# A change to a kernel

A Trainium2 kernel in raw Bass. Each change is traced through the code before it is run; then its result is given, and at the end why.

## The inputs

From the reference program:

~~~python
D_MODEL = 1024
BATCH = 1
SEQ = 256
DEPTH = 2
CTX_LEN = 256
GRID_W = 64
HEAD_DIM = 64
N_HEADS_A = 8
N_KV_A = 2
N_HEADS_B = 8
N_KV_B = 2
WINDOW = 128
BLOCK = 128
D_FF = -(-8 * D_MODEL // (3 * 256)) * 256
ROPE_THETA = 10000.0
NORM_EPS = 1e-6
NEG_INF = -1e30
Q_A = N_HEADS_A * HEAD_DIM
KV_A = N_KV_A * HEAD_DIM
Q_B = N_HEADS_B * HEAD_DIM
KV_B = N_KV_B * HEAD_DIM
IN_SIZES = (Q_A, KV_A, KV_A, Q_B, KV_B, KV_B, D_MODEL, D_MODEL)
IN_COLS = Q_A + 2 * KV_A + Q_B + 2 * KV_B + 2 * D_MODEL
ROPE_THETA_2 = 500000.0
ROPE_DIM = 16
Q_BLOCK = 128
DSA_HEADS = 8
DSA_HEAD_DIM = 64
DSA_NOPE_DIM = DSA_HEAD_DIM - ROPE_DIM
DSA_KV_RANK = 128
DSA_V_DIM = 64
IDX_HEADS = 4
IDX_DIM = 64
INDEX_TOPK = 256
SB_HEADS = 8
SB_HEAD_DIM = 64
ML_HEADS = 4
ML_HEAD_DIM = 128
ML_CHUNK = 64
ML_CONV = 4
N_BRANCHES = 3
BRANCH_WIDTH = 512
DSA_Q_WIDTH = DSA_HEADS * DSA_HEAD_DIM
SB_WIDTH = SB_HEADS * SB_HEAD_DIM
ML_WIDTH = ML_HEADS * ML_HEAD_DIM
W_IN_COLS = sum(IN_WIDTHS)
def setup_inputs(seed=0):
    out = dict(first_inputs(seed))
    for name, value in second_inputs(seed + 1).items():
        if name != "x":
            out[name + "_2"] = value
    return out
def setup_inputs(seed=0):
    import zlib
    import numpy as np
    out = dict(_drawn_inputs(seed))
    spreads = {}
    factors = {'b_ada': 3.24,
     'norm1_g': 8.0,
     'norm2_g': 4.394,
     'q_norm_g': 8.0,
     'k_norm_g': 8.0,
     'sink_a': 8.0,
     'dsa_kv_norm_w_2': 8.0,
     'ml_i_bias_2': 200.0,
     'ml_norm_w_2': 8.0,
     'norm_w_2': 3.034,
     'final_norm_w_2': 22.52}
    for name, (base, spread) in spreads.items():
        noise = np.random.default_rng([zlib.crc32(name.encode()), seed]).standard_normal(out[name].shape)
        drawn = base * np.exp(spread * noise) if base else spread * noise
        out[name] = __import__('jax').numpy.asarray(drawn.astype(out[name].dtype))
    for name, factor in factors.items():
        out[name] = (out[name] * factor).astype(out[name].dtype)
    return out
~~~

## The kernel

This version passes the check below. Parts that the changes do not touch are left out, as marked.

~~~python
from contextlib import ExitStack
from itertools import chain
import concourse.bass as bass
from concourse import mybir
P = 128
D = 1024
KT = D // P
SEQ = 256
ALLT = 512
HD = 64
NH = 8
FF = 2816
# ... lines 13 to 18 left out
BLK = 8
# ... lines 20 to 22 left out
N_LAYERS = 2
ADA_EARLY = 4
LAG = (1, 2)
ODD = 48
# ... lines 27 to 32 stand in the diff
ACTF = mybir.ActivationFunctionType
AX = mybir.AxisListType
W2 = dict(dq=512, ckv=128, kr=16, iq=256, ik=64, iw=4, dz=512, sq=512, sk=512, sv=512, sz=512,
          mqk=1024, mv=512, mi=4, mf=4, mo=512, mz=512, mg=3072)
# ... lines 37 to 40 left out
VEC = dict(c=16, b_ada=96, g1=16, g2=16, gf=8, qg=2, kg=2, sink=16, nw=16, kvw=2, conv=64,
# ... lines 42 to 47 left out
    return out, at
CONST_AT, CONST_N = offsets(CONST)
CONST2_AT, CONST2_N = offsets(CONST2)
VEC_AT, VEC_N = offsets(VEC)
# ... lines 52 to 58 stand in the diff
class Order:
    def __init__(self, plain, total, source=None):
        self.stream_plain, self.total = sorted(plain), total
        self.stream_split = [n for n in range(total) if n not in plain]
# ... lines 63 to 66 left out
        self.kept = []
        self.released, self.split_no, self.splits, self.lo_engine = set(), {}, [], {}
        self.pool_share, self.hold = (0, 1), False
        self.sweeps, self.left_at, self.block_of, self.sweep_of = 0, {}, {}, {}
# ... lines 71 to 73 left out
    def step(self, *name):
        self.steps.append(name)
    def fill(self, blocks):
        for _ in range(blocks):
# ... lines 78 to 88 left out
    def prepare(self, most=None):
        if self.hold and not most or self.draft:
            return
        while self.next_split < self.total and most != 0:
            n = self.next_split
            if n not in self.plain:
                ahead = sum(m >= self.left for m in self.splits[-PAIRS:])
                if ahead >= PAIRS or n >= self.loaded or n > self.left + PAIRS and any(
                        m not in self.released for m in range(self.left, n)):
                    return
                i = len(self.splits)
                e = "pool" if i % self.pool_share[1] < self.pool_share[0] else "dve"
                self.lo_count[e] += 1
                self.split_no[n], self.lo_engine[n], self.lo_no[n] = i, e, self.lo_count[e]
                self.splits.append(n)
                self.step("split", n)
                most = most and most - 1
                self.released.add(n)
                self.reload()
            elif n >= self.left + SLOTS - 1 and n not in self.released:
                return
            self.next_split += 1
# ... lines 111 to 129 left out
    def linear(self, stage, layer, j, evac=None, last=False):
        blocks = BLOCKS[stage]
        for k in range(blocks):
            self.use(self.at // BLK)
            self.block_of[stage, layer, j, k] = self.at
            self.at += 1
            if k == blocks - 1:
                self.sweeps += 1
                self.sweep_of[stage, layer, j] = self.sweeps
            self.step("lin", stage, layer, j, k)
            if k == blocks - 1:
                self.hold = self.hold or last
                self.swept(self.sweeps)
                if evac:
                    evac(j)
            yield
    def together(self, tiles, evac=None):
        if not self.kept:
            self.reserve(len(tiles))
        slots = list(self.kept)
        for k in range(BLK):
            for slot, (stage, layer, j) in zip(slots, tiles):
                self.split_by_now(slot)
                self.block_of[stage, layer, j, k] = slot * BLK + k
                if k == BLK - 1:
                    self.sweeps += 1
                    self.sweep_of[stage, layer, j] = self.sweeps
                self.step("lin", stage, layer, j, k)
                if k == BLK - 1:
                    self.kept.pop(0)
                    self.swept(self.sweeps)
                    if evac:
                        evac(j)
                yield
    def token(self, stage, layer, tiles, width):
        start = self.at
        for t0 in range(0, tiles, 2):
            self.at = start
            for k in range(KT):
# ... lines 169 to 171 left out
                last = t0 + 2 == tiles and self.at % BLK == 0 or k == KT - 1
# ... lines 173 to 207 left out
    def run(self, steps):
        for _ in steps:
            pass
def order_of_work(plain, total):
    return walk(Order(plain, total, walk(Order(plain, total)).source))
def walk(o):
    o.reload()
    def norm_sums(m, k):
        if k > 1:
            o.step("sqsum", m, k - 1)
        o.step("sq", m, k)
    def some(pieces, n):
        for _ in range(n):
            next(pieces, None)
    def norm_root(m, pieces=iter(())):
        if ADA_AT.get(m):
            o.reserve(2 if m[0] == "n1" else 3)
# ... lines 225 to 232 stand in the diff
        for k in tiles:
            o.step("norm", m, k)
            if k > tiles[0]:
                o.step("normlo", m, k - 1)
            some(pieces, ADA_FILL[2])
        o.step("normlo", m, tiles[-1])
        for _ in pieces:
            pass
        if tiles[-1] == KT - 1:
            o.hold = False
            o.prepare()
    def chunks(*which):
        return chain.from_iterable(o.ada(c) for c in which)
# ... lines 246 to 251 left out
    def first(l):
        last = l == N_LAYERS - 1
        n = SEQ if last else ALLT
        if l:
            pieces = chunks(*ADA_AT["n1", l])
# ... lines 257 to 260 left out
        else:
# ... lines 262 to 264 left out
            pieces = chunks(3, 1)
# ... lines 266 to 275 left out
        def queries():
            pieces = [o.ada(c) for c in ADA_AT.get(("Q", l), ())]
# ... lines 278 to 292 left out
        def fill():
            pieces = [o.ada(c, False) for c in ADA_AT["G", l]]
# ... lines 295 to 328 left out
        for half in range(2):
# ... lines 330 to 344 left out
        for j in range(KT):
            def evac(j):
# ... lines 347 to 351 left out
        pieces = chunks(*ADA_AT["n2", l])
        norm_root(("n2", l), pieces)
        norm_tiles(("n2", l), range(KT), pieces)
        after = ("n1", 1) if not last else ("nf", 0)
        for half in range(2):
            if not half:
                o.run(o.together([("FG", l, 0), ("FU", l, 0), ("FG", l, 1)]))
                o.collect()
                if not last:
                    for part in range(2):
                        o.step("gs", 1, 0, part)
                o.run(o.linear("FU", l, 1))
            for j in range(0 if half else 2, FC):
                o.run(o.linear("FG", l, FC * half + j))
                o.run(o.linear("FU", l, FC * half + j))
# ... lines 367 to 387 stand in the diff
        o.step("hscale", "hc", l, 0)
        o.fill(8)
        o.step("totok", l, 0)
        o.step("totok", l, 1)
        for j in (1, 4, 5, 2, 6, 7, 8, 9):
            o.step("rope", "X", l, j)
            o.fill(8)
        o.rest()
        o.run(o.token("SV", l, 2, 512))
# ... lines 397 to 422 left out
        def pipeline(stages, count, fills, picking=False):
# ... lines 424 to 478 left out
        for j in range(KT):
            if j + 1 < KT:
                o.step("gate3", l, j + 1)
            for g in range(3):
                o.run(o.linear("BR", l, 3 * j + g))
                if g == 1:
                    o.step("mix2", l, j)
            o.step("mix3", l, j)
            o.step("mix3lo", l, j)
        after = ("nw", 1) if l == 0 else ("fw", 0)
# ... lines 489 to 496 stand in the diff
    first_norm = ("n1", 0)
    for k in range(KT):
        norm_sums(first_norm, k)
    o.run(o.ada(2))
    o.step("sqsum", first_norm, KT - 1)
    o.step("mean", first_norm)
    o.run(o.ada(0))
    o.reserve(3, {2: 2})
    o.step("bcast", first_norm)
    o.collect()
# ... lines 507 to 514 stand in the diff
    for k in range(KT):
        o.step("norm", ("fw", 0), k)
    return o
def numbered(steps):
    count, number = {}, {}
    for s in steps:
        count[s[0]] = count.get(s[0], 0) + 1
        number[s] = count[s[0]]
    return number
# ... lines 524 to 530 stand in the diff
        if s[0] == "tok" and s[4] == KT - 1:
            for t in (s[3], s[3] + 1):
                count["act"] += 1
                number[s[1], s[2], t] = ("drained_act", count["act"])
    return number
def psum_banks(steps):
    turns = dict(acc=0, lgt=0, trp=0)
    few, held, bank = False, set(), {}
    def turn(of):
        banks = dict(acc=[0, 1] if few else [0, 1, 2, 3, 4], lgt=[2, 3, 4], trp=[5, 6])[of]
# ... lines 541 to 546 left out
        kind = s[0]
        if kind in ("few", "many"):
# ... lines 549 to 559 left out
        elif kind in ("score", "latent", "read", "centre"):
            bank[s] = turn("lgt")
        elif kind in ("stick", "stay"):
            bank[s] = (turn("lgt"), turn("lgt"))
        elif kind in ("adac", "rope", "totok", "absorb", "turn2", "blend", "gcol"):
# ... lines 565 to 578 left out
        self.engine, self.sems, self.reached = engine, sems, {}
    def wait_ge(self, name, value):
        if self.reached.get(name, 0) < value:
            self.engine.wait_ge(self.sems[name], value)
            self.reached[name] = value
SEMAPHORES = """
in_vec in_x in_ctx in_ident in_cst2 in_cst in_uk in_uv out_written
hi lo_pool lo_dve tile drained_act drained_dve
fixed silu_zero silu col nsink
ada adacopy adac mod gs
sq sqsum mean var pow root bcast scaled norm_hi normlo hscale
rope_pe rope_sin rope
S masked_max sink_max sunk exp sunk_exp even turn turned_act turned_dve PV delivered_act delivered_dve
# ... lines 592 to 598 stand in the diff
weigh_b weigh weigh_w weigh_exp weigh_e weighed read read_out centre centred remember
parts_hi parts gate3 mixed2 mixed3 mix3_hi mix3
dve_own act_own block2
""".split()
def build(nc, plain, stream, consts, consts2, vectors, uk, uv, x_in, ctx_in, out):
    work = order_of_work(plain, stream.shape[0])
    steps = work.steps
    no = numbered(steps)
    drained = drains(steps)
    bank_of = psum_banks(steps)
    with ExitStack() as ctx:
        def sb(name, shape, dtype=F32, scope=ctx):
            return scope.enter_context(nc.sbuf_tensor(name, shape, dtype))
        S = {name: ctx.enter_context(nc.semaphore(name)) for name in SEMAPHORES}
# ... lines 613 to 620 left out
        gfw, col, gcol = (small[:, 32 + 8 * i:40 + 8 * i] for i in range(3))
# ... lines 622 to 629 left out
        banks = [ctx.enter_context(nc.psum_tensor(f"bank{i}", [P, 512], F32)) for i in range(8)]
        ones = sb("ones", [P, P])
        square_sum = sb("square_sum", [P, ALLT])
        xc = sb("xc", [P, KT, ALLT])
# ... lines 634 to 649 left out
        for l in range(N_LAYERS):
# ... lines 651 to 666 left out
            ffn.close()
        block1.close()
        block2 = ExitStack()
# ... lines 670 to 672 left out
        sq2 = [sb(f"sq2_{i}", [P, SEQ], scope=block2) for i in range(2)]
        hsq2 = sb("hsq2", [P, SEQ], scope=block2)
        ubuf = sq2
        hh2, hl2 = (sb(f"h2_{i}", [P, KT, SEQ], F32R, scope=block2) for i in range(2))
# ... lines 677 to 689 stand in the diff
            prob2[l] = [sb(f"prob2{l}_{i}", [P, 384], scope=attn) for i in range(4)]
            probT2[l] = [sb(f"probT2{l}_{i}", [P, 384], scope=attn) for i in range(2)]
            attn.close()
            B[l] = [sb(f"B{i}_{l}", [P, 12, SEQ], F32R, scope=merge) for i in range(2)]
            merge.close()
            scope.close()
        block2.close()
        C = xc[:, :, SEQ:ALLT]
        def vector(name, i, n=1):
            return vec[:, VEC_AT[name] + i:VEC_AT[name] + i + n]
# ... lines 700 to 746 left out
        def out_of(l, b, t, g, odd):
            src = banks[7].rearrange("p (i o t) -> p o i t", o=2, t=P)[head(g), odd, :, :]
# ... lines 749 to 757 left out
        def tensor_program():
# ... lines 759 to 766 left out
            def moving(stage, l, j, k):
                n = tokens(stage, l)
                if stage in ("K", "Q", "G"):
                    pe.wait_ge("normlo", no["normlo", ("n1", l), k])
# ... lines 771 to 777 left out
                    return M[l][0][:, k, :], M[l][1][:, k, :]
                if stage in ("FG", "FU"):
                    pe.wait_ge("normlo", no["normlo", ("n2", l), k])
                    return hh[l][:, k, 0:n], hl[l][:, k, 0:n]
# ... lines 782 to 787 stand in the diff
                    return B[l][0][:, 4 * (2 - g) + k, :], B[l][1][:, 4 * (2 - g) + k, :]
                if stage == "O2":
                    pe.wait_ge("mix3", no["mix3lo", l, k])
                else:
                    pe.wait_ge("normlo", no["normlo", ("nw", l), k])
                return hh2[:, k, :], hl2[:, k, :]
            for step in steps:
                kind, key = step[0], step[1:]
                if kind == "lin":
# ... lines 797 to 804 left out
                    if k == BLOCKS[stage] - 1:
                        ins.then_inc(S["tile"], 1)
                        freed[b] = drained[stage, l, j]
                elif kind == "tok":
# ... lines 809 to 813 left out
                    src = (hh[l], hl[l]) if stage == "V" else (hh2, hl2)
# ... lines 815 to 818 left out
                    pe.wait_ge("normlo", no["normlo", m, k])
# ... lines 820 to 825 left out
                    if k == KT - 1:
                        for i, b in enumerate(pair):
                            freed[b] = drained[stage, l, t0 + i]
# ... lines 829 to 853 left out
                elif kind == "mean":
                    m = key[0]
                    n, mean, g = normed(m)
# ... lines 857 to 862 left out
                    else:
                        pe.wait_ge("sqsum", no["sqsum", m, KT - 1])
                    for t in range(n // P):
                        ins = mm(banks[b][:, t * g:(t + 1) * g], squares(m)[:, t * P:(t + 1) * P], mean, start=True, stop=True)
                    ins.then_inc(S["mean"], 1)
                elif kind == "bcast":
                    m = key[0]
                    n, _, g = normed(m)
# ... lines 871 to 873 left out
                    pe.wait_ge("root", no["mean", m])
# ... lines 875 to 878 left out
                    ins.then_inc(S["bcast"], 1)
# ... lines 880 to 888 left out
                elif kind == "rope":
                    name, l, j = key
                    x, n, rot, _, _ = rope_of(*key)
# ... lines 892 to 901 left out
                    else:
                        pe.wait_ge(*drained[name, l, j])
# ... lines 904 to 916 left out
                elif kind == "turn":
                    l, i, b_, t, j = key
                    _, w = keys_of(t)
# ... lines 920 to 928 left out
                elif kind == "PV":
# ... lines 930 to 936 left out
                    pe.wait_ge(*drained["V", l, 3])
# ... lines 938 to 948 left out
                elif kind == "totok":
# ... lines 950 to 955 left out
                    else:
                        pe.wait_ge(*drained["X", l, 3])
# ... lines 958 to 961 left out
                elif kind == "score":
# ... lines 963 to 966 left out
                    pe.wait_ge("rope", no["rope", "X", l, 1])
                    pe.wait_ge("rope", no["rope", "X", l, 4 + hd // 2])
# ... lines 969 to 971 left out
                elif kind == "stick":
                    l, p = key
                    for i in range(2):
# ... lines 975 to 978 left out
                        pe.wait_ge(*drained["SQ", l, p])
                        pe.wait_ge(*drained["SK", l, p])
# ... lines 981 to 990 left out
                        mm(banks[b][:, 0:384], const("upper"), e[:, 0:384], start=True, stop=False)
                        mm(banks[b][:, 128:256], ones[:, :], e[:, 256:384], start=False, stop=True).then_inc(S["stay"], 1)
                        freed[b] = ("stayed", 2 * no[step] - 1 + i)
                elif kind == "stuck":
# ... lines 995 to 1000 stand in the diff
                        pe.wait_ge("stick_a", 2 * no[step] - 1 + i)
                        mm(banks[7][head(i), 0:256], SV[l][:, 0, head(hd)], a[:, 0:256], start=True, stop=False)
                        mm(banks[7][head(i), P:256], SV[l][:, 1, head(hd)], a[:, 256:384],
                           start=False, stop=True).then_inc(S["stuck"], 1)
                    freed[7] = ("stuck_out", no[step])
                elif kind == "absorb":
# ... lines 1007 to 1010 left out
                    pe.wait_ge("rope", no["rope", "X", l, 6 + hd // 2])
# ... lines 1012 to 1015 left out
                elif kind == "latent":
                    l, hd = key
                    b, a, half = bank_of[step], lat[hd % 2], head(hd % 2)
# ... lines 1019 to 1021 left out
                    pe.wait_ge("rope", no["rope", "X", l, 2])
# ... lines 1023 to 1085 left out
                elif kind == "read":
# ... lines 1087 to 1090 left out
                    pe.wait_ge(*drained["MV", l, 1])
# ... lines 1092 to 1105 left out
        def scalar_program():
# ... lines 1107 to 1115 left out
            for step in steps:
                kind, key = step[0], step[1:]
                if kind == "split":
# ... lines 1119 to 1121 left out
                    if i >= PAIRS:
                        act.wait_ge("tile", work.left_at[work.splits[i - PAIRS]])
                    do(high[:, i % PAIRS, :], raw[:, slot % SLOTS, :], ACTF.Copy).then_inc(S["hi"], 1)
                elif kind == "lin" and key[3] == BLOCKS[key[0]] - 1 and DRAIN[key[0]] == "act":
                    stage, l, j, _ = key
                    n = tokens(stage, l)
                    src = banks[bank_of["lin", stage, l, j]][:, 0:n]
                    act.wait_ge("tile", work.sweep_of[stage, l, j])
                    if stage == "FG":
# ... lines 1131 to 1133 left out
                        ins = do(gt[l][j % 2][:, 0:n], src, ACTF.Silu)
                    elif stage == "CV":
                        if 8 * l + j >= 2:
                            act.wait_ge("conv", 8 * l + j - 1)
                        ins = do(ubuf[j % 2][:, 0:n], src, ACTF.Copy)
                    elif stage == "Q":
                        ins = do(Q[l][:, j, :], src, ACTF.Copy, scale=0.125 if j < 4 else 1.0)
                    elif stage == "K":
# ... lines 1142 to 1149 stand in the diff
                        ins = do(DQS[l][:, 4 + j, :], src, ACTF.Copy, scale=0.125)
                    elif stage == "SK":
                        ins = do(X[l][:, 6 + j, :], src, ACTF.Copy)
                    elif stage == "Z":
                        ins = do(Z[l][:, j, :], src, ACTF.Copy)
                    elif stage == "MO":
                        ins = do(DQS[l][:, 8 + j, :], src, ACTF.Copy)
                    else:
                        ins = do(MG[l][:, j, :], src, ACTF.Copy)
                    ins.then_inc(S["drained_act"], 1)
                elif kind == "tok" and key[3] == KT - 1:
                    stage, l, t0, k = key
                    act.wait_ge("tile", work.sweep_of[stage, l, t0, k])
                    for i, b in enumerate(bank_of["tok", stage, l, t0]):
                        if stage == "V":
                            do(V[l][:, t0 + i, :], banks[b][:, 0:256], ACTF.Copy).then_inc(S["drained_act"], 1)
                        else:
                            do((SV if stage == "SV" else MV)[l][:, t0 + i, :], banks[b][:, 0:512],
                               ACTF.Copy).then_inc(S["drained_act"], 1)
                elif kind == "adacopy":
# ... lines 1170 to 1173 left out
                    do(ada_part[:, :], banks[bank_of["ada", c]][:, :], ACTF.Copy).then_inc(S["adacopy"], 1)
                elif kind == "sq":
# ... lines 1176 to 1178 left out
                    if name[0] == "h":
                        if no["mean", m] > 1:
                            act.wait_ge("mean", no["mean", m] - 1)
                        if name == "hk":
                            act.wait_ge(*drained["K", l, 1])
                        elif name == "hc":
                            act.wait_ge(*drained["X", l, 0])
                        elif name[:2] == "hm":
                            act.wait_ge("centred", no["centre", l, int(name[2:])])
                        else:
                            act.wait_ge(*drained["Q", l, int(name[2:])])
# ... lines 1190 to 1194 left out
                    elif name == "n2":
                        act.wait_ge(*drained["O", l, k])
                    elif name in ("n1", "nf"):
                        act.wait_ge(*drained["FD", 0 if name == "n1" else 1, KT + k])
                    else:
                        act.wait_ge(*drained["O2", 0 if name == "nw" else 1, k])
                    if k == 0:
                        if no["mean", m] > 1:
                            act.wait_ge("mean", no["mean", m] - 1)
                        dst = square_sum
                    else:
                        if k > 2:
                            act.wait_ge("sqsum", no["sqsum", m, k - 2])
                        dst = (sq if name[:2] in ("n1", "n2", "nf") else sq2)[k % 2]
                    if name == "nf":
                        do(dst[:, 0:SEQ], xc[:, k, 0:SEQ], ACTF.Square)
# ... lines 1211 to 1216 stand in the diff
                    if step == ("norm", ("n1", 0), 5):
                        nc.scalar.dma_start(cst[:, :], consts).then_inc(S["in_cst"], 16)
                        nc.scalar.dma_start(cst2[:, P:], consts2[:, P:]).then_inc(S["in_cst2"], 16)
                    n = normed(m)[0]
                    t = tmp[k % 2]
                    if name in ("n1", "n2"):
                        which = 0 if name == "n1" else 1
                        if name == "n2":
                            act.wait_ge("tile", work.sweep_of["PB", l, KT - 1])
                        elif l:
                            act.wait_ge("tile", work.sweep_of["FU", l - 1, FT - 1])
# ... lines 1228 to 1233 left out
                    elif name == "nw":
                        if l:
                            act.wait_ge("tile", work.sweep_of["O2", l - 1, KT - 1])
                        act.wait_ge("scaled", no[step])
                        do(hh2[:, k, :], t[:, 0:n], ACTF.Copy).then_inc(S["norm_hi"], 1)
# ... lines 1239 to 1254 left out
                elif kind == "turn":
                    l, i, b_, t, j = key
                    _, w = keys_of(t)
# ... lines 1258 to 1260 left out
                    do(probT[l][2 * (i % LAG[l])][:, 0:w], banks[bank_of[step][0]][:, 0:w], ACTF.Copy).then_inc(S["turned_act"], 1)
                elif kind == "deliver":
                    l, b_, t = key
                    act.wait_ge("PV", 8 * no[step])
                    for odd in range(2):
                        src, dst = out_of(l, b_, t, 0, odd)
                        ins = do(dst, src, ACTF.Copy)
                    ins.then_inc(S["delivered_act"], 1)
                elif kind == "hm":
# ... lines 1270 to 1273 left out
                    act.wait_ge("tile", work.sweep_of["G", l, 15])
                    do(hh[l][:, j, 0:n], Q[l][:, j, :], ACTF.Copy).then_inc(S["hm_hi"], 1)
                elif kind == "sig":
                    l, i = key
                    act.wait_ge(*drained["G", l, i])
                    do(G[l][:, i, :], G[l][:, i, :], ACTF.Sigmoid).then_inc(S["sig"], 1)
                elif kind == "mix":
                    l, j = key
                    act.wait_ge("mixed", no[step])
                    do(M[l][0][:, j, :], G[l][:, j, :], ACTF.Copy).then_inc(S["mix_hi"], 1)
                elif kind == "lin" and key[0] == "FU" and key[3] == KT - 1:
                    stage, l, j, _ = key
                    if j == FC:
                        act.wait_ge("tile", work.sweep_of["FD", l, KT - 1])
                    act.wait_ge(*drained["FU", l, j])
                    do(hid[l][0][:, j % FC, :], gt[l][j % 2][:, :], ACTF.Copy).then_inc(S["hid_hi"], 1)
                elif kind == "block2":
                    act.wait_ge("tile", work.sweep_of["FD", 1, 2 * KT - 1])
                    act.wait_ge("scaled", norm_no(("nw", 0), KT - 1))
# ... lines 1293 to 1295 left out
                elif kind == "totok":
                    l, i = key
                    act.wait_ge("totok", no[step])
                    do(hxt[l][:, i, :], banks[bank_of[step]][:, 0:SEQ], ACTF.Copy).then_inc(S["totoked"], 1)
                elif kind == "score":
# ... lines 1301 to 1305 left out
                    do(prob2[l][hd][:, 0:w], banks[bank_of[step]][:, 0:w], ACTF.Relu).then_inc(S["relu"], 1)
# ... lines 1307 to 1368 left out
                elif kind == "weigh":
# ... lines 1370 to 1377 left out
                    do(em[:, 0:SEQ], b[:, SEQ:512], ACTF.Exp, scale=-1.0).then_inc(S["weigh_e"], 1)
                elif kind == "parts":
# ... lines 1380 to 1386 left out
                    do(B[l][0][:, c, :], Z[l][:, c, :], ACTF.Copy).then_inc(S["parts_hi"], 1)
                elif kind == "gate3":
                    l, j = key
                    t = MG[l].rearrange("p (g j) t -> p g j t", j=KT)[:, :, j, :]
                    act.wait_ge(*drained["MG", l, 16 + j])
                    do(t, t, ACTF.Sigmoid).then_inc(S["gate3"], 1)
                elif kind == "mix3":
                    l, j = key
                    act.wait_ge("mixed3", no[step])
                    act.wait_ge("tile", work.sweep_of["MG", l, 23])
                    do(hh2[:, j, :], MG[l][:, j, :], ACTF.Copy).then_inc(S["mix3_hi"], 1)
            act.wait_ge("scaled", norm_no(("fw", 0), KT - 1))
            nc.scalar.dma_start(out, xc[:, :, 0:SEQ]).then_inc(S["out_written"], 16)
            act.wait_ge("out_written", 16)
        def gpsimd_program():
# ... lines 1402 to 1404 left out
            for step in steps:
                kind, key = step[0], step[1:]
                if kind == "split" and work.lo_engine[key[0]] == "pool":
# ... lines 1408 to 1410 left out
                    tt(low[:, i % PAIRS, :], raw[:, slot % SLOTS, :], high[:, i % PAIRS, :].bitcast(F32),
                       ALU.subtract).then_inc(S["lo_pool"], 1)
                elif kind == "mean":
                    m = key[0]
                    n, _, g = normed(m)
# ... lines 1416 to 1419 left out
                elif kind == "fold":
                    f = few[no["mean", key[0]] % 2]
                    pool.wait_ge("var2", 1)
                    tt(f[:, 10:12], f[:, 2:4], halves[:, 0:2], ALU.pow).then_inc(S["pow2"], 1)
                elif kind == "gate_out":
# ... lines 1425 to 1428 left out
                    tt(Z[l][:, 8:12, :], Z[l][:, 8:12, :], DQS[l][:, 0:4, :], ALU.mult).then_inc(S["dsa_pool"], 1)
                    tt(Z[l][:, 4:8, :], Z[l][:, 4:8, :], DQS[l][:, 4:8, :], ALU.mult).then_inc(S["sb_pool"], 1)
        def sync_program():
            sp = Queue(nc.sync, S)
            nc.sync.dma_start(xc[:, :, 0:SEQ], x_in).then_inc(S["in_x"], 16)
            nc.sync.dma_start(xc[:, :, SEQ:ALLT], ctx_in).then_inc(S["in_ctx"], 16)
            for n in range(stream.shape[0]):
                before = n - SLOTS
                if before >= 0:
                    if before in work.split_no:
                        sp.wait_ge(*split_done(before))
                    else:
                        sp.wait_ge("ada", work.ada_slots[before])
                nc.sync.dma_start(raw[:, n % SLOTS, :], stream[work.source[n]]).then_inc(S[f"slot{n % SLOTS}"], 16)
        def vector_program():
            dve = Queue(nc.vector, S)
            tt = nc.vector.tensor_tensor
            stt = nc.vector.scalar_tensor_tensor
# ... lines 1447 to 1458 left out
            tt(gfw[:, :], vector("gf", 0, KT), vector("nw", 0, KT), ALU.mult).then_inc(S["gfw"], 1)
            ts(small_sink[:, :], vector("sink", 0, 16), -1.0, None, ALU.mult).then_inc(S["nsink"], 1)
            for step in steps:
                kind, key = step[0], step[1:]
                if kind == "split" and work.lo_engine[key[0]] == "dve":
                    slot = key[0]
                    i = work.split_no[slot]
# ... lines 1466 to 1472 stand in the diff
                    if DRAIN[stage] == "dve":
                        dve.wait_ge("tile", work.sweep_of[stage, l, j])
                    if stage in ("PA", "PB"):
                        i = 0 if stage == "PA" else 1
                        dve.wait_ge("sig", no["sig", l, 8 * i + j])
                        g = G[l][:, 8 * i + j, :]
                        tt(g, ps[:, 0:n], g, ALU.mult).then_inc(S["drained_dve"], 1)
                    elif stage in ("O", "FD"):
# ... lines 1481 to 1487 left out
                        ins.then_inc(S["drained_dve"], 1)
                    elif stage == "FU":
                        t = gt[l][j % 2][:, :]
                        dve.wait_ge(*drained["FG", l, j])
                        tt(t, ps[:, 0:n], t, ALU.mult).then_inc(S["drained_dve"], 1)
                        dve.wait_ge(*drained["FU", l, j])
                        dve.wait_ge("hid_hi", FT * l + j + 1)
                        tt(hid[l][1][:, j % FC, :], t, hid[l][0][:, j % FC, :].bitcast(F32), ALU.subtract).then_inc(S["hid"], 1)
                    elif stage == "BR":
# ... lines 1497 to 1499 left out
                        tt(t, ps[:, 0:n], t, ALU.mult).then_inc(S["drained_dve"], 1)
                    elif stage == "O2":
                        dve.wait_ge("kept", KT)
                        tt(xc[:, j, 0:n], ps[:, 0:n], xc[:, j, 0:n], ALU.add).then_inc(S["drained_dve"], 1)
                    elif stage == "CV":
                        u = ubuf[j % 2]
                        w = [vector("conv", 32 * l + 8 * i + j) for i in range(4)]
                        dve.wait_ge(*drained["CV", l, j])
# ... lines 1508 to 1522 left out
                elif kind == "gs":
                    l, which, half = key
# ... lines 1525 to 1529 left out
                elif kind == "sqsum":
# ... lines 1531 to 1534 left out
                    if k > 1:
                        dve.wait_ge("sqsum", no["sqsum", m, k - 1])
                    tt(square_sum[:, 0:n], square_sum[:, 0:n], s[:, 0:n], ALU.add).then_inc(S["sqsum"], 1)
                elif kind == "mean":
                    m = key[0]
                    n, _, g = normed(m)
                    w, f = n // P * g, few[no[step] % 2]
                    ms, r = f[:, 0:w], f[:, 8:8 + w]
                    dve.wait_ge("mean", no[step])
                    if no[step] > 2:
                        dve.wait_ge("bcast", no[step] - 2)
                    ts(ms, banks[bank_of["norm", m]][:, 0:w], EPS, None, ALU.add).then_inc(S["var"], 1)
                    dve.wait_ge("pow", no[step])
                    own += 1
                    stt(out=ms, in0=ms, scalar=-0.5, in1=r, op0=ALU.mult, op1=ALU.mult).then_inc(S["dve_own"], 1)
# ... lines 1550 to 1559 left out
                elif kind == "fold":
# ... lines 1561 to 1565 left out
                    tt(ms, banks[bank_of["norm", m]][:, 2:4], first, ALU.mult).then_inc(S["dve_own"], 1)
# ... lines 1567 to 1570 left out
                    ts(ms, ms, EPS, None, ALU.add).then_inc(S["var2"], 1)
                    dve.wait_ge("pow2", 1)
                    own += 1
                    stt(out=ms, in0=ms, scalar=-0.5, in1=r, op0=ALU.mult, op1=ALU.mult).then_inc(S["dve_own"], 1)
# ... lines 1575 to 1579 left out
                    stt(out=r, in0=ms, scalar=1.5, in1=r, op0=ALU.add, op1=ALU.mult).then_inc(S["dve_own"], 1)
                    dve.wait_ge("dve_own", own)
                    tt(r, r, first, ALU.mult).then_inc(S["root"], 1)
                elif kind == "norm":
                    m, k = key
# ... lines 1585 to 1594 stand in the diff
                        if k >= 2:
                            dve.wait_ge("normlo", no["normlo", m, k - 2])
                    if name in ("n1", "n2"):
                        which = 0 if name == "n1" else 1
                        dve.wait_ge("gs", no["gs", l, which, k // 4])
                        for s in range(n // SEQ):
                            c = slice(s * SEQ, (s + 1) * SEQ)
                            ins = stt(out=t[:, c], in0=xc[:, k, c], scalar=gs[:, l, which, k, s:s + 1], in1=rs[:, c],
# ... lines 1603 to 1609 left out
                elif kind == "keep":
                    k = key[0]
                    dve.wait_ge("scaled", norm_no(("nw", 0), KT - 1))
                    stt(out=xc[:, k, 0:SEQ], in0=xc[:, k, 0:SEQ], scalar=vector("gf", k), in1=banks[7][:, 0:SEQ],
                        op0=ALU.mult, op1=ALU.mult).then_inc(S["kept"], 1)
                elif kind == "normlo":
# ... lines 1616 to 1622 left out
                    if name == "nw":
                        tt(hl2[:, k, :], t[:, 0:n], hh2[:, k, :].bitcast(F32), ALU.subtract).then_inc(S["normlo"], 1)
                    else:
# ... lines 1626 to 1630 left out
                        ins.then_inc(S["normlo"], 1)
                elif kind == "hscale":
# ... lines 1633 to 1636 left out
                    dve.wait_ge("bcast", no["bcast", m])
                    stt(out=x, in0=x, scalar=g, in1=banks[bank_of["norm", m]][:, 0:n],
                        op0=ALU.mult, op1=ALU.mult).then_inc(S["hscale"], 1)
                elif kind == "rope":
                    x, n, _, cos, sin = rope_of(*key)
                    dve.wait_ge(*(("in_cst2", 16) if key[0] == "X" else ("in_cst", 16)))
# ... lines 1643 to 1652 left out
                elif kind == "S":
# ... lines 1654 to 1667 left out
                    if b_ == 0:
# ... lines 1669 to 1674 left out
                        tt(st[:, 4:6], st[:, 0:2], small_sink[:, of_sink], ALU.subtract).then_inc(S["sunk"], 1)
# ... lines 1676 to 1690 left out
                elif kind == "turn":
                    l, i, b_, t, j = key
                    _, w = keys_of(t)
# ... lines 1694 to 1697 left out
                elif kind == "deliver":
                    l, b_, t = key
                    dve.wait_ge("PV", 8 * no[step])
                    for odd in range(2):
                        src, dst = out_of(l, b_, t, 1, odd)
# ... lines 1703 to 1914 left out
def weight_stream(np, i):
# ... lines 1916 to 1945 left out
        for half in range(2):
# ... lines 1947 to 1955 left out
    def second(l):
        w = i["w_in_2"][l]
        at, _ = offsets(W2)
# ... lines 1959 to 2069 left out
~~~

## The check

Each version is built for the chip and then run in the instruction-level simulator with its race detector on. The run must end, and the outputs must be finite and agree with the reference within bounds. A version can fail by a data race, a semaphore race, a deadlock, NaN or inf, wrong values, a read of memory that it has not written, or a refusal by the build. The simulator fills memory that was never written with NaN and refuses most reads of bytes that still belong to an earlier tile.

## Change 1, to the kernel above

~~~diff
--- before.py
+++ after.py
@@ -27,6 +27,7 @@
 ADA_AT = {("n1", 0): (), ("Q", 0): (4, 5), ("G", 0): (6, 7, 8, 9, 10, 11), ("n2", 0): (12, 13, 14, 15),
           ("n1", 1): (16, 17, 18, 19), ("G", 1): (20, 21), ("n2", 1): (22, 23)}
 ADA_FILL = (5, 7, 3)
+EARLY_FILL = ((8, 18, 3), (8, 9, 3))
 F32 = mybir.dt.float32
 F32R = mybir.dt.float32r
 ALU = mybir.AluOpType
@@ -52,7 +53,7 @@
 BLOCKS = dict(K=8, Q=8, G=8, PA=4, PB=4, O=8, FG=8, FU=8, FD=FC,
               X=8, DQ=8, SQ=8, SK=8, CV=8, Z=8, MO=8, MG=8, BR=4, O2=8)
 DRAIN = dict(K="act", Q="act", G="act", PA="dve", PB="dve", O="dve", FG="act", FU="dve", FD="dve",
-             X="act", DQ="act", SQ="act", SK="act", CV="act", Z="act", MO="act", MG="act", BR="dve", O2="dve",
+             X="xout", DQ="act", SQ="act", SK="act", CV="act", Z="act", MO="act", MG="act", BR="dve", O2="dve",
              V="act", SV="act", MV="act")
 def tokens(stage, layer):
     return ALLT if layer == 0 and stage in ("Q", "G", "PA", "PB", "O", "FG", "FU", "FD") or stage == "K" else SEQ
@@ -225,8 +226,6 @@
         some(pieces, ADA_FILL[0])
         o.step("sqsum", m, KT - 1)
         o.step("mean", m)
-        if m[0] == "nf":
-            o.step("fold", m)
         some(pieces, ADA_FILL[1])
         o.step("bcast", m)
     def norm_tiles(m, tiles=range(KT), pieces=iter(())):
@@ -367,21 +366,45 @@
             for j in range(KT):
                 def evac(j):
                     norm_sums(after, j - KT)
-                o.run(o.linear("FD", l, KT * half + j, evac if half else None, half and j == KT - 1))
+                    if last:
+                        early(0, j - KT)
+                o.run(o.linear("FD", l, KT * half + j, evac if half else None, half and j == KT - 1 and not last))
+    def early(l, k):
+        if k:
+            o.step("earlylo", l, k - 1)
+        o.step("early", l, k)
     def second(l):
-        if l:
-            norm_root(("nw", l))
-        norm_tiles(("nw", l))
-        o.run(o.together([("X", l, j) for j in range(3)]))
+        sums, m, out = ("nw", 1) if l else ("nf", 0), ("nw", l), []
+        pieces = chain(o.together([("X", l, j) for j in range(2)], out.append),
+                       *(o.linear("X", l, j, out.append) for j in range(2, 6)))
+        o.step("sqsum", sums, KT - 1)
+        o.step("earlylo", l, KT - 1)
+        some(pieces, EARLY_FILL[l][0])
+        o.step("mean", sums)
+        if not l:
+            o.step("fold", sums)
+        some(pieces, EARLY_FILL[l][1])
+        o.step("bcast", sums)
+        o.step("rootcopy", l)
+        for k in range(KT):
+            o.step("norm", m, k)
+            if k:
+                o.step("normlo", m, k - 1)
+            some(pieces, EARLY_FILL[l][2])
+            if out:
+                o.step("xout", l, out.pop(0))
+        o.step("normlo", m, KT - 1)
+        for _ in pieces:
+            pass
+        while out:
+            o.step("xout", l, out.pop(0))
+        o.run(o.together([("DQ", l, j) for j in range(3)]))
         if not l:
             o.step("block2")
-        for j in range(3, 6):
-            o.run(o.linear("X", l, j))
-        for j in range(4):
-            o.run(o.linear("DQ", l, j))
-            if not l:
-                o.step("keep", 2 * j)
-                o.step("keep", 2 * j + 1)
+        o.run(o.linear("DQ", l, 3))
+        if not l:
+            for k in range(KT):
+                o.step("keep", k)
         o.filling.append(chain(chain.from_iterable(o.linear("SQ", l, j) for j in range(4)),
                                chain.from_iterable(o.linear("SK", l, j) for j in range(4))))
         head_norm(("hc", l))
@@ -489,8 +512,10 @@
         for j in range(KT):
             def evac(j):
                 norm_sums(after, j)
+                if not l:
+                    early(1, j)
             if j > 1:
-                o.run(o.linear("O2", l, j, evac, j == KT - 1))
+                o.run(o.linear("O2", l, j, evac, l and j == KT - 1))
             elif j == 1:
                 o.run(o.together([("O2", l, i) for i in range(2)], evac))
     o.hold = True
@@ -507,8 +532,6 @@
     o.step("gs", 0, 0, 0)
     for l in range(N_LAYERS):
         first(l)
-    o.prepare(1)
-    norm_root(("nf", 0))
     for l in range(N_LAYERS):
         second(l)
     norm_root(("fw", 0))
@@ -524,7 +547,10 @@
 def drains(steps):
     count, number = dict(act=0, dve=0), {}
     for s in steps:
-        if s[0] == "lin" and s[4] == BLOCKS[s[1]] - 1:
+        if s[0] == "xout":
+            count["dve"] += 1
+            number["X", s[1], s[2]] = ("drained_dve", count["dve"])
+        if s[0] == "lin" and s[4] == BLOCKS[s[1]] - 1 and s[1] != "X":
             e = DRAIN[s[1]]
             count[e] += 1
             number[s[1], s[2], s[3]] = ("drained_" + e, count[e])
@@ -592,7 +618,7 @@
 hm_hi hm sig mixed mix_hi mix hid_hi hid
 totok totoked score relu scored conv select
 stick stick_abs stick_exp stick_ln stick_e stay stayed stick_a stuck stuck_out
-var2 pow2 gfw kept
+var2 pow2 gfw kept early_hi early roots
 rows rows_exp rows_ln rows_g rows_G
 absorb absorbed latent latent_max latent_exp latent_p turn2 turned2 blend blended lift lifted
 gcol gcoled qk_silu z_silu o_gate z_out dsa_pool sb_pool
@@ -677,13 +703,16 @@
         sel = sb("select", [P, 384], scope=block2)
         ones4 = sb("ones4", [4, SEQ], scope=block2)
         lat = [sb(f"lat{i}", [P, SEQ], scope=block2) for i in range(2)]
-        DQS, Z, MG, X, SV, MV, hxt, prob2, probT2, B = ({} for _ in range(10))
+        DQS, Z, MG, X, SV, MV, hxt, prob2, probT2, B, U = ({} for _ in range(11))
         for l in range(N_LAYERS):
             scope, attn, merge = (ExitStack() for _ in range(3))
             DQS[l] = sb(f"dqs{l}", [P, 12, SEQ], scope=scope)
             Z[l] = sb(f"z{l}", [P, 12, SEQ], scope=scope)
             MG[l] = sb(f"mg{l}", [P, 24, SEQ], scope=scope)
             X[l] = sb(f"x{l}", [P, 10, SEQ], scope=attn)
+            early = ExitStack()
+            U[l] = [sb(f"U{i}_{l}", [P, KT, SEQ], F32R, scope=early) for i in range(2)]
+            early.close()
             SV[l] = sb(f"SV{l}", [P, 2, 512], scope=attn)
             MV[l] = sb(f"MV{l}", [P, 2, 512], scope=attn)
             hxt[l] = sb(f"hx{l}", [P, 7, SEQ], scope=attn)
@@ -782,6 +811,9 @@
                 if stage == "FD":
                     pe.wait_ge("hid", FT * l + FC * (j // KT) + k + 1)
                     return hid[l][0][:, k, :], hid[l][1][:, k, :]
+                if stage == "X":
+                    pe.wait_ge("early", no["earlylo", l, k])
+                    return U[l][0][:, k, :], U[l][1][:, k, :]
                 if stage == "BR":
                     g = j % 3
                     pe.wait_ge("parts", 3 * l + g + 1)
@@ -995,6 +1027,7 @@
                     l, p = key
                     if 7 in freed:
                         pe.wait_ge(*freed[7])
+                    pe.wait_ge(*drained["X", l, 5])
                     pe.wait_ge(*drained["SV", l, 1])
                     for i in range(2):
                         a, hd = prob2[l][2 * (p % 2) + i], 2 * p + i
@@ -1142,8 +1175,6 @@
                         ins = do(K[l][:, j, :], src, ACTF.Copy)
                     elif stage == "G":
                         ins = do(G[l][:, j, :], src, ACTF.Copy)
-                    elif stage == "X":
-                        ins = do(X[l][:, j, :], src, ACTF.Copy)
                     elif stage == "DQ":
                         ins = do(DQS[l][:, j, :], src, ACTF.Copy, scale=0.125)
                     elif stage == "SQ":
@@ -1211,6 +1242,16 @@
                         do(dst[:, SEQ:n], xc[:, k, 0:SEQ], ACTF.Square, scale=vector("gf", k)).then_inc(S["sq"], 1)
                         continue
                     do(dst[:, 0:n], xc[:, k, 0:n], ACTF.Square).then_inc(S["sq"], 1)
+                elif kind == "early":
+                    l, k = key
+                    act.wait_ge(*(drained["O2", 0, k] if l else drained["FD", 1, KT + k]))
+                    act.wait_ge("gfw", 1)
+                    g = vector("nw", KT + k) if l else gfw[:, k:k + 1]
+                    do(U[l][0][:, k, :], xc[:, k, 0:SEQ], ACTF.Copy, scale=g).then_inc(S["early_hi"], 1)
+                elif kind == "rootcopy":
+                    l = key[0]
+                    act.wait_ge("bcast", no["bcast", ("nw", 1) if l else ("nf", 0)])
+                    do(lat[0][:, :], banks[7][:, 0:SEQ] if l else banks[7][:, SEQ:ALLT], ACTF.Copy).then_inc(S["roots"], 1)
                 elif kind == "norm":
                     m, k = key
                     name, l = m
@@ -1466,7 +1507,18 @@
                     dve.wait_ge("hi", i + 1)
                     tt(low[:, i % PAIRS, :], raw[:, slot % SLOTS, :], high[:, i % PAIRS, :].bitcast(F32),
                        ALU.subtract).then_inc(S["lo_dve"], 1)
-                elif kind == "lin" and key[3] == BLOCKS[key[0]] - 1:
+                elif kind == "earlylo":
+                    l, k = key
+                    g = vector("nw", KT + k) if l else gfw[:, k:k + 1]
+                    dve.wait_ge("early_hi", no["early", l, k])
+                    stt(out=U[l][1][:, k, :], in0=xc[:, k, 0:SEQ], scalar=g, in1=U[l][0][:, k, :].bitcast(F32),
+                        op0=ALU.mult, op1=ALU.subtract).then_inc(S["early"], 1)
+                elif kind == "xout":
+                    l, j = key
+                    dve.wait_ge("roots", l + 1)
+                    dve.wait_ge("tile", work.sweep_of["X", l, j])
+                    tt(X[l][:, j, :], banks[bank_of["lin", "X", l, j]][:, 0:SEQ], lat[0][:, :], ALU.mult).then_inc(S["drained_dve"], 1)
+                elif kind == "lin" and key[3] == BLOCKS[key[0]] - 1 and key[0] != "X":
                     stage, l, j, _ = key
                     n = tokens(stage, l)
                     ps = banks[bank_of["lin", stage, l, j]]
@@ -1585,10 +1637,9 @@
                     name, l = m
                     n = normed(m)[0]
                     rs, t = banks[7], tmp[k % 2]
-                    if m == ("nw", 0):
-                        rs = banks[7][:, SEQ:ALLT]
-                        dve.wait_ge("gfw", 1)
-                        dve.wait_ge("bcast", no["bcast", ("nf", 0)])
+                    if name == "nw":
+                        rs = lat[0]
+                        dve.wait_ge("roots", l + 1)
                     else:
                         dve.wait_ge("bcast", no["bcast", m])
                     if name != "fw":
~~~

### Trace

1. The diff, hunk by hunk.
 - `EARLY_FILL` is added: two triples of weight blocks per layer.
 - `DRAIN["X"]` changes from "act" to "xout".
 - `norm_root` loses its `fold` step.
 - FD and O2 evacuations gain `early` and `earlylo` steps. The `last` argument that sets `hold` is dropped for FD of layer 1 and O2 of layer 0.
 - `second` is rewritten: X runs on an unnormalised U, then mean, fold, bcast, `rootcopy`, norm and `xout`. DQ 0..2 go through `together`, and `keep` follows DQ 3.
 - `prepare(1)` and `norm_root(("nf", 0))` are removed.
 - `drains` counts X at `xout`. Semaphores `early_hi`, `early`, `roots` are added.
 - U[l] is two [128, 8, 256] F32R tensors, placed after X[l] and closed before SV[l].
 - PE reads U for X; `stuck` gains a wait on X 5.
 - ACT loses the X copy and gains `early` and `rootcopy`. DVE gains `earlylo` and `xout`, and excludes X from the lin branch.
 - The nw norm reads `lat[0]` instead of bank 7.

2. Algebra. For l=0, U holds xc·`gfw`, and `gfw` is gf·nw for layer 0. The old norm multiplied by the root in `banks[7][:, SEQ:ALLT]`. That root is one number per token, so W·(xc·g)·r equals W·(xc·g·r). For l=1, the gain is `vector("nw", KT + k)`, columns 8..15 of nw=16, and the root is `banks[7][:, 0:SEQ]`. `rootcopy` picks the same halves. `earlylo` computes xc·g − hi, which supplies the rounding remainder. The values agree with the earlier formula.

3. Are U's bytes written before PE reads them? `early` writes U hi and increments `early_hi`; `earlylo` waits `no["early", l, k]`, writes U lo and increments `early`. PE waits `early` at `no["earlylo", l, k]`. First trip: l=0, k=0 gives 1. Middle: k=4 gives 5. Last of layer 1: k=7 gives 16. The steps go early 0, then earlylo 0, early 1, and so on; earlylo 7 comes at the start of `second`. The first X piece is drawn after that step, so eight earlylo steps per layer precede PE's use. All tiles are covered.

4. Are `early`'s inputs ready? ACT waits `drained["FD", 1, KT + k]` or `drained["O2", 0, k]`, and `gfw`. xc's last write is the DVE add that makes that increment. DVE's own read of xc in `earlylo` is ordered through `early_hi`. `keep` later overwrites xc for l=0: it is behind earlylo on DVE, and earlylo waited for the ACT read. Closed.

5. Does U share bytes with live tiles? U takes 2·8·256·4 = 16384 bytes per partition, where SV, MV, hxt and prob2 begin.
 For l=1, U[1] covers part of layer 0's attention buffers and B[0]. `early(1, 0)` waits for O2 0 of layer 0. O2 stands behind every BR in PE order, and the Trainium skill's TensorE page says matmuls start and end in program order, so BR's reads of B are over. B came from the attention results, so their readers are past too.
 Afterwards SV[1], MV[1] and hxt[1] are written only after PE results that follow all 48 X blocks, since `for _ in pieces: pass` exhausts them before DQ. Closed for l=1.

6. U[0] and block1. block2 is opened after `block1.close()`, so U[0] reuses block1 addresses while FD 9..15 of layer 1 still read `hid[1]`. Do they overlap? The tiles printed before U in block2 include hh2 and hl2 16 KiB, sq2 and hsq2 3 KiB, sel 1.5 KiB, ones4 1 KiB, lat 2 KiB, then DQS 12, Z 12, MG 24, X 10. U[0] thus starts at least about 81.5 KiB into block2. The position of `hid[1]` is in left-out lines, so no overlap is shown. This place stays open but not charged.

7. `lat[0]` for l=0 also reuses block1. `rootcopy` waits bcast, which needs root, mean and sqsum 7. That sum needs the square of the last FD output, so FD is complete. `xout` and norm wait `roots`; X[0] and hh2 are written after that. The drains of DQ 0..2 now precede the `block2` step, but DQ matmuls wait `normlo` of nw, which follows the same chain.

8. Counting `drained_dve`. In `drains`, xout adds one in step order; DVE executes xout steps in that order, with one increment each. The lin branch excludes X in both places, so no X increment is counted twice. ACT's X lin misses `DRAIN == "act"`, and `drained_act` drops X in both program and count. Consistent.

9. Can X fill the banks and lock? acc has five banks and X has six tiles. Layer 0: 8 + 18 = 26 blocks before bcast, so X 0 and 1 (16 blocks), X 2 (8) and two blocks of X 3: four tiles open. After k=0, 29 blocks are out and `xout 0` is issued; k=1 issues `xout 1`. X 4 starts at block 32, and X 5 at block 40, during k=4. By then xout 0..2 stand in DVE's order, each needing only `roots` and an earlier tile. Layer 1: 8 + 9 = 17 blocks before bcast, so X 2 has one block; the remaining 31 are 24 in the loop and 7 after. The final `while out` issues the rest. X 5's wait on X 0's drain is met. DVE's norm waits for `roots`, produced by ACT after bcast, and PE's bcast needs no later DVE step.

10. Was `norm_root`'s work kept? `sqsum`, `mean`, `fold`, `bcast` stand in the same order, fold only for l=0. `together` calls `reserve(len(tiles))` when `kept` is empty. `hold` is no longer set before these norms, so the missing `hold = False` of `norm_tiles` strands nothing. `reserve` itself is left out.

11. Bank 7 and lat hazards. `rootcopy` reads bank 7 on ACT; `keep` reads it on DVE. Could the two collide? `keep` waits `scaled` of nw 7, whose norm waited `roots`, so the reads are apart. `stuck` next writes bank 7: PE has passed normlo and X 5, both after rootcopy. The X 5 wait also puts every xout read of `lat[0]` before PE work behind `stuck`. rootcopy of layer 1 follows layer 0's attention entirely.

12. Legality. xout takes one PSUM and one SBUF input, within the Trainium skill's one PSUM tensor limit for VectorE. `early` is ACT from SBUF with a [P,1] scale; `rootcopy` reads PSUM on ACT. `rs` is now 256 wide, and n for nw is 256.

13. X's readers. The hc squares, totok and rope take `drained["X", …]`, which now names `drained_dve`, so their waits follow the change. Some rope lines are left out.

14. Weighing: no printed line gives a fault. The riskiest new access is U[0]'s write under the running FD, resting on hidden placement. For U[1] it is closed by `act.wait_ge(*(drained["O2", 0, k] …))`. The forecast is a pass, with a data race on U[0] as the main residual risk.

Verdict before the run: it passes the check (chance of passing: 71 in 100).

### Result

The version passed the check.

## Why change 1 passed

A near version failed with a data race:

~~~text
PsumBankConflict: PSUM bank conflict (core 0): Activation READ(bank7) and the earlier DVE READ(bank7) both use PSUM bank 7, partitions 0-31, and nothing orders them: the earlier instruction is DVE instruction #1106 and engine Activation is only synchronized with DVE instructions through #1102.
[cut]
~~~

From that version to this one:

~~~diff
--- before.py
+++ after.py
@@ -1638,8 +1638,7 @@
                     n = normed(m)[0]
                     rs, t = banks[7], tmp[k % 2]
-                    if m == ("nw", 0):
-                        rs = banks[7][:, SEQ:ALLT]
-                        dve.wait_ge("gfw", 1)
-                        dve.wait_ge("bcast", no["bcast", ("nf", 0)])
+                    if name == "nw":
+                        rs = lat[0]
+                        dve.wait_ge("roots", l + 1)
                     else:
                         dve.wait_ge("bcast", no["bcast", m])
~~~

The easiest place to break is bank 7 just after `bcast`. The change adds an ACT reader, `rootcopy`, which reads `banks[7][:, SEQ:ALLT]` or `banks[7][:, 0:SEQ]` after waiting for `bcast`. In the near version the DVE nw norm also read bank 7 and waited for `bcast` (in layer 0 for `gfw` too), not for `roots`. Both engines were released by the same PE event, and neither waited for the other.

The message reports exactly such a pair: Activation READ(bank7) against DVE instruction #1106, with Activation synchronized with DVE only through #1102. It does not name the steps; the repair, which alters only the nw norm's source and wait, points to `rootcopy` and an nw norm.

The passing version replaces that read with `rs = lat[0]` and `dve.wait_ge("roots", l + 1)`. DVE then reads SBUF, after the copy. The printed `xout` also reads `lat[0]`, and `keep`, which still reads bank 7, waits for `scaled` of the last nw norm, hence for `roots`.

The rule that decides is that two engines must not access one PSUM bank and 32-partition quadrant unordered, reads included. The Trainium skill's PSUM page states it, measuring ScalarE read against VectorE read, and the message agrees. Before the change there was no `rootcopy`, so the norm had no ACT partner there.

The trace in hindsight. One wording in step 1 is false: `EARLY_FILL` holds one triple per layer, two in all, not two per layer. Step 11 came nearest to deciding it: it ordered `rootcopy` before `keep` on bank 7 through `roots`. It did not say that the norm's own move to `lat[0]` removes the closest conflict; steps 1 and 7 record only the new read and its wait. Step 14 ranked U[0]'s write as riskiest instead.

Step 6 left the position of `hid[1]` open because the lines are left out; the simulator run reported no race there, which settles nothing about a chip. Step 10 leaned on the unprinted `reserve`, and step 13 on unprinted rope lines. The recounts hold: at least about 81.5 KiB before U[0], 16384 bytes for U, and 26 and 17 blocks before `bcast`.

To carry over. When a change adds a copy of a PSUM bank on a second engine, check every other engine's read of that bank and quadrant: each must be ordered with the copy, since a shared wait on the producer orders neither reader against the other.
